# A change to a kernel

A Trainium2 kernel in Tile. Each change is traced through the code before it is run; then its result is given, and at the end why.

## The reference

~~~python
import jax, jax.numpy as jnp
from jax import lax
import numpy as np
D_MODEL = 1024
BATCH = 1
SEQ = 512
DEPTH = 2
CHUNK = 64
N_MIXERS = 2
N_LAYERS_A = (DEPTH + N_MIXERS - 1) // N_MIXERS
N_LAYERS_B = DEPTH // N_MIXERS
CONV_A_WIDTH = 31
CONV_B_WIDTH = 3
N_GROUPS = 4
EXPERTS_PER_GROUP = 8
N_EXPERTS = N_GROUPS * EXPERTS_PER_GROUP
TOP_K = 2
D_EXPERT = D_MODEL // 2
ROUTE_BLOCK = 128
ALPHA = (2.0 * DEPTH) ** 0.25
BETA = (8.0 * DEPTH) ** -0.25
LN_EPS = 1e-5
kernel_name = "hybrid_conv_hmoe_deepnorm_adaln"
def layer_norm(x, g, b):
    xf = x.astype(jnp.float32)
    mu = jnp.mean(xf, axis=-1, keepdims=True)
    var = jnp.mean(jnp.square(xf - mu), axis=-1, keepdims=True)
    y = (xf - mu) * lax.rsqrt(var + LN_EPS)
    return (y * g.astype(jnp.float32) + b.astype(jnp.float32)).astype(x.dtype)
def causal_depthwise_conv(u, w):
    k = w.shape[0]
    return lax.conv_general_dilated(
        u, w[:, None, :].astype(u.dtype), window_strides=(1,), padding=[(k - 1, 0)],
        dimension_numbers=("NWC", "WIO", "NWC"), feature_group_count=u.shape[-1])
def conformer_conv(h, w_in, b_in, w_dw, b_dw, ln_g, ln_b, w_out, b_out):
    a, g = jnp.split(h @ w_in + b_in, 2, axis=-1)
    u = a * jax.nn.sigmoid(g)
    u = causal_depthwise_conv(u, w_dw) + b_dw
    u = jax.nn.silu(layer_norm(u, ln_g, ln_b))
    return u @ w_out + b_out
def short_gated_conv(h, w_in, w_dw, w_out):
    gb, gc, v = jnp.split(h @ w_in, 3, axis=-1)
    u = causal_depthwise_conv(gc * v, w_dw)
    return (gb * u) @ w_out
def hierarchical_moe(h, w_group, b_group, w_router, b_router, w_gate, w_up, w_down):
    bsz, seq, d = h.shape
    t = bsz * seq
    xf = h.reshape(t, d)
    g_logits = (xf @ w_group + b_group).astype(jnp.float32)
    g_probs = jax.nn.softmax(g_logits, axis=-1)
    g_idx = jnp.argmax(g_logits, axis=-1).astype(jnp.int32)
    g_w = jnp.take_along_axis(g_probs, g_idx[:, None], axis=-1)
    e_logits = (xf @ w_router + b_router).astype(jnp.float32).reshape(t, N_GROUPS, EXPERTS_PER_GROUP)
    e_logits = jnp.take_along_axis(e_logits, g_idx[:, None, None], axis=1)[:, 0]
    e_probs = jax.nn.softmax(e_logits, axis=-1)
    top_p, top_e = lax.top_k(e_probs, TOP_K)
    top_p = top_p / jnp.sum(top_p, axis=-1, keepdims=True)
    weights = (g_w * top_p).reshape(-1)
    flat_e = (g_idx[:, None] * EXPERTS_PER_GROUP + top_e.astype(jnp.int32)).reshape(-1)
    n_assign = t * TOP_K
    order = jnp.argsort(flat_e)
    sorted_e = flat_e[order]
    sorted_tok = (order // TOP_K).astype(jnp.int32)
    counts = jnp.zeros((N_EXPERTS,), jnp.int32).at[flat_e].add(1)
    starts = jnp.cumsum(counts) - counts
    padded = (counts + ROUTE_BLOCK - 1) // ROUTE_BLOCK * ROUTE_BLOCK
    pad_ends = jnp.cumsum(padded)
    pad_starts = pad_ends - padded
    dest = pad_starts[sorted_e] + (jnp.arange(n_assign, dtype=jnp.int32) - starts[sorted_e])
    n_slots = n_assign + N_EXPERTS * ROUTE_BLOCK
    n_blocks = n_slots // ROUTE_BLOCK
    slot_tok = jnp.full((n_slots,), t, jnp.int32).at[dest].set(sorted_tok)
    block_start = jnp.arange(n_blocks, dtype=jnp.int32) * ROUTE_BLOCK
    block_e = jnp.minimum(jnp.sum(pad_ends[None, :] <= block_start[:, None], axis=-1), N_EXPERTS - 1)
    x_pad = jnp.concatenate([xf, jnp.zeros((1, d), xf.dtype)], axis=0)
    xb = x_pad[slot_tok].reshape(n_blocks, ROUTE_BLOCK, d)
    def expert_block(args):
        xblk, e = args
        hid = jax.nn.silu(xblk @ w_gate[e]) * (xblk @ w_up[e])
        return hid @ w_down[e]
    yb = lax.map(expert_block, (xb, block_e)).reshape(n_slots, d)
    contrib = weights[order][:, None].astype(xf.dtype) * yb[dest]
    y = jnp.zeros((t, d), xf.dtype).at[sorted_tok].add(contrib)
    return y.reshape(bsz, seq, d)
def setup_inputs(seed: int = 0) -> dict:
    key = jax.random.key(seed)
    ks = jax.random.split(key, 26)
    D, F = D_MODEL, D_EXPERT
    nrm = lambda k, shape, s: jax.random.normal(k, shape, jnp.float32) * s
    return {
        "x": nrm(ks[0], (BATCH, SEQ, D), 1.0),
        "c": nrm(ks[1], (BATCH, D), 1.0),
        "ada_w": nrm(ks[2], (DEPTH, D, 6 * D), 0.5 * D ** -0.5),
        "ada_b": nrm(ks[3], (DEPTH, 6 * D), 0.01),
        "a_w_in": nrm(ks[4], (N_LAYERS_A, D, 2 * D), D ** -0.5),
        "a_b_in": nrm(ks[5], (N_LAYERS_A, 2 * D), 0.01),
        "a_w_dw": nrm(ks[6], (N_LAYERS_A, CONV_A_WIDTH, D), CONV_A_WIDTH ** -0.5),
        "a_b_dw": nrm(ks[7], (N_LAYERS_A, D), 0.01),
        "a_ln_g": 1.0 + nrm(ks[8], (N_LAYERS_A, D), 0.01),
        "a_ln_b": nrm(ks[9], (N_LAYERS_A, D), 0.01),
        "a_w_out": nrm(ks[10], (N_LAYERS_A, D, D), BETA * D ** -0.5),
        "a_b_out": nrm(ks[11], (N_LAYERS_A, D), 0.01),
        "b_w_in": nrm(ks[12], (N_LAYERS_B, D, 3 * D), D ** -0.5),
        "b_w_dw": nrm(ks[13], (N_LAYERS_B, CONV_B_WIDTH, D), CONV_B_WIDTH ** -0.5),
        "b_w_out": nrm(ks[14], (N_LAYERS_B, D, D), BETA * D ** -0.5),
        "mix_ln_g": 1.0 + nrm(ks[15], (DEPTH, D), 0.01),
        "mix_ln_b": nrm(ks[16], (DEPTH, D), 0.01),
        "ffn_ln_g": 1.0 + nrm(ks[17], (DEPTH, D), 0.01),
        "ffn_ln_b": nrm(ks[18], (DEPTH, D), 0.01),
        "r_w_group": nrm(ks[19], (DEPTH, D, N_GROUPS), D ** -0.5),
        "r_b_group": nrm(ks[20], (DEPTH, N_GROUPS), 0.01),
        "r_w_expert": nrm(ks[21], (DEPTH, D, N_EXPERTS), D ** -0.5),
        "r_b_expert": nrm(ks[22], (DEPTH, N_EXPERTS), 0.01),
        "e_w_gate": nrm(ks[23], (DEPTH, N_EXPERTS, D, F), D ** -0.5),
        "e_w_up": nrm(ks[24], (DEPTH, N_EXPERTS, D, F), D ** -0.5),
        "e_w_down": nrm(ks[25], (DEPTH, N_EXPERTS, F, D), BETA * F ** -0.5),
    }
def reference(x, c, ada_w, ada_b, a_w_in, a_b_in, a_w_dw, a_b_dw, a_ln_g, a_ln_b, a_w_out, a_b_out,
              b_w_in, b_w_dw, b_w_out, mix_ln_g, mix_ln_b, ffn_ln_g, ffn_ln_b,
              r_w_group, r_b_group, r_w_expert, r_b_expert, e_w_gate, e_w_up, e_w_down):
    c_act = jax.nn.silu(c)
    for i in range(DEPTH):
        mods = (c_act @ ada_w[i] + ada_b[i])[:, None, :]
        sh_m, sc_m, g_m, sh_f, sc_f, g_f = jnp.split(mods, 6, axis=-1)
        h = x * (1.0 + sc_m) + sh_m
        j = i // N_MIXERS
        if i % N_MIXERS == 0:
            y = conformer_conv(h, a_w_in[j], a_b_in[j], a_w_dw[j], a_b_dw[j],
                               a_ln_g[j], a_ln_b[j], a_w_out[j], a_b_out[j])
        else:
            y = short_gated_conv(h, b_w_in[j], b_w_dw[j], b_w_out[j])
        x = layer_norm(ALPHA * x + (1.0 + g_m) * y, mix_ln_g[i], mix_ln_b[i])
        h = x * (1.0 + sc_f) + sh_f
        y = hierarchical_moe(h, r_w_group[i], r_b_group[i], r_w_expert[i], r_b_expert[i],
                             e_w_gate[i], e_w_up[i], e_w_down[i])
        x = layer_norm(ALPHA * x + (1.0 + g_f) * y, ffn_ln_g[i], ffn_ln_b[i])
    return x
_drawn_inputs = setup_inputs
def setup_inputs(seed=0):
    import zlib
    import numpy as np
    out = dict(_drawn_inputs(seed))
    spreads = {}
    factors = {'a_b_in': 7.358,
     'a_b_dw': 4.652,
     'a_ln_g': 5.368,
     'a_ln_b': 7.573,
     'a_b_out': 3.825,
     'mix_ln_b': 2.744,
     'ffn_ln_g': 2.949,
     'ffn_ln_b': 8.099,
     'r_b_group': 4.645,
     'r_b_expert': 6.759}
    for name, (base, spread) in spreads.items():
        noise = np.random.default_rng([zlib.crc32(name.encode()), seed]).standard_normal(out[name].shape)
        drawn = base * np.exp(spread * noise) if base else spread * noise
        out[name] = __import__('jax').numpy.asarray(drawn.astype(out[name].dtype))
    for name, factor in factors.items():
        out[name] = (out[name] * factor).astype(out[name].dtype)
    return out
~~~

## The kernel

This version passes the check below. Parts that the changes do not touch are left out, as marked.

~~~python
from collections import deque
from contextlib import ExitStack
from itertools import zip_longest
import concourse.bass as bass
import concourse.tile as tile
from concourse import mybir
from concourse._compat import with_exitstack
F32 = mybir.dt.float32
F32R = mybir.dt.float32r
BF = mybir.dt.bfloat16
I32 = mybir.dt.int32
AF = mybir.ActivationFunctionType
OP = mybir.AluOpType
AX = mybir.AxisListType
ET = mybir.EngineType
D = 1024
SEQ = 512
KD = 8
NQ = 4
DEPTH = 2
NE = 32
NG = 4
CAP = 64
TAPS = 31
ALPHA = (2.0 * DEPTH) ** 0.25
EPS = 1e-5
RING = 6
NW2 = 21
LAST = 3
BIG = 1e30
FAR = 4096.0
PASSES = ((2, 2), (1, 1, 1, 1), (4,), (2, 2), (3, 1), (2, 2), (4,), (2, 2), (2, 2), (3, 1), (4,), (2, 2), (2, 2),
          (2, 2), (4,), (1, 1, 1, 1))
NP = len(PASSES)
SLOTS = [n for p in PASSES for n in p]
FIRST = [sum(len(p) for p in PASSES[:g]) for g in range(NP)]
RANKS = [-2, -1] + [0] * (NE - 2)
for _r, _p in enumerate(sorted(range(2, NE), key=lambda p: (-SLOTS[p], p))):
    RANKS[_p] = _r
STEPS = (0, 2, 2, 2, 2, 1, 1, 0)
TAPS_PE = (0, 0, 0, 0, 0, 0, 0, 10)
TAPS_G = (12, 12, 12, 12, 12, 11, 11, 6)
@with_exitstack
def trunk_kernel(ctx: ExitStack, tc: tile.TileContext, x, c, ada_w, ada_b, a_w_in, a_b_in, a_w_dw, a_b_dw,
                 a_ln_g, a_ln_b, a_w_out, a_b_out, b_w_in, b_w_dw, b_w_out, mix_ln_g, mix_ln_b, ffn_ln_g,
                 ffn_ln_b, r_w_group, r_b_group, r_w_expert, r_b_expert, e_w_gate, e_w_up, e_w_down, out,
                 dbg=None, stop=None):
    nc = tc.nc
    sb = ctx.enter_context(tc.tile_pool(name="sb", bufs=1))
    pp = ctx.enter_context(tc.tile_pool(name="pp", bufs=1, space=bass.MemoryType.PSUM))
    ctx.enter_context(tc.manual_schedule())
    V, S, G, PE = nc.vector, nc.scalar, nc.gpsimd, nc.tensor
    def T(shape, dt, tag, bufs=1):
        return sb.tile(shape, dt, name=tag, tag=tag, bufs=bufs)
    def W(shape, dt=F32):
        return sb.tile(shape, dt, name="w2", tag="w2", bufs=NW2)
    def M(shape, dt=F32):
        return sb.tile(shape, dt, name="w4", tag="w4", bufs=4)
    PB = {"a": 4, "b": 2, "c": 2}
    def P(tag, shape=(128, 512)):
        return pp.tile(list(shape), F32, name="p" + tag, tag=tag, bufs=PB[tag])
    def bc(ap, shape):
        return ap.to_broadcast(shape)
    todo, have = deque(), deque()
    state = {"out": 0}
    ids = {}
    def pump(n=RING):
        while todo and state["out"] < n:
            have.append(todo.popleft()())
            state["out"] += 1
    def unit():
        return have.popleft()
    def done(n=1):
        state["out"] -= n
        pump()
    def R(shape):
        return sb.tile(shape, F32, name="ring", tag="ring", bufs=RING)
    def u_ada(i, r, kp):
        def f():
            t = R([128, 2, 2048])
            nc.sync.dma_start(t, ada_w[i, kp * 256:(kp + 1) * 256, r * 2048:(r + 1) * 2048]
                              .rearrange("(k p) n -> p k n", p=128))
            return t
        return f
    def u_ada1(i, v, kq):
        def f():
            t = R([128, 4, D])
            w = ada_w[i, kq * 512:(kq + 1) * 512, v * D:(v + 1) * D].rearrange("(k p) n -> p k n", p=128)
            for z in (slice(0, 3), slice(3, 4)) if kq else (slice(0, 4),):
                nc.sync.dma_start(t[:, z], w[:, z])
            return t
        return f
    def u_ain(q):
        def f():
            t = R([128, KD, 2, 256])
            for h in (1, 0):
                nc.sync.dma_start(t[:, :, h, :], a_w_in[0, :, h * D + q * 256:h * D + q * 256 + 256]
                                  .rearrange("(k p) n -> p k n", p=128))
            return t
        return f
    def u_bin(nb):
        def f():
            t = R([128, 3, KD, 128])
            for z, part in enumerate((1, 2, 0)):
                nc.sync.dma_start(t[:, z], b_w_in[0, :, part * D + nb * 128:part * D + nb * 128 + 128]
                                  .rearrange("(k p) n -> p k n", p=128))
            return t
        return f
    def u_out(w, h):
        def f():
            t = R([128, 4, D])
            nc.sync.dma_start(t, w[h * 512:(h + 1) * 512, :].rearrange("(k p) n -> p k n", p=128))
            return t
        return f
    def experts(i, g):
        if g == 0:
            return [slice(0, 1), slice(1, 2)]
        if (i, g) not in ids:
            ids[i, g] = [bass.ds(nc.values_load(ids[i][:1, p:p + 1], engines=[ET.SP], min_val=0, max_val=NE - 1), 1)
                         for p in range(FIRST[g], FIRST[g] + len(PASSES[g]))]
        return ids[i, g]
    def u_gu(i, g, u):
        def f():
            n = 4 // len(PASSES[g])
            t = R([128, 4 // n, n, 2, 512])
            for s, e in enumerate(experts(i, g)):
                for z, w in enumerate((e_w_gate, e_w_up)):
                    nc.sync.dma_start(t[:, s, :, z, :], w[i, e, u * n * 128:(u + 1) * n * 128, :]
                                      .rearrange("o (k p) n -> p (o k) n", p=128))
            return t
        return f
    def u_dn(i, g, u):
        def f():
            n = 4 // len(PASSES[g])
            t = R([128, 4 // n, n, D])
            for s, e in enumerate(experts(i, g)):
                nc.sync.dma_start(t[:, s], e_w_down[i, e, u * n * 128:(u + 1) * n * 128, :]
                                  .rearrange("o (k p) n -> p (o k) n", p=128))
            return t
        return f
    def q_ada(i, r):
        return [u_ada(i, r, kp) for kp in range(4)]
    todo += [u_ada1(0, 1, 0), u_ada1(0, 1, 1), u_ain(0), u_ada1(0, 0, 0), u_ada1(0, 0, 1)]
    rest = deque(q_ada(0, 1) + q_ada(0, 2) + q_ada(1, 0))
    for nb, n in enumerate(STEPS):
        todo += [u_ain(nb // 2)] if nb and nb % 2 == 0 else []
        todo += [rest.popleft() for _ in range(n)]
    for i in range(DEPTH):
        if i == 1:
            todo += [u_bin(nb) for nb in range(3)] + [u_ada1(1, 4, 0), u_ada1(1, 4, 1)] + [u_bin(nb) for nb in range(3, KD)]
        else:
            todo += list(rest)[:-1]
        todo += [u_out((a_w_out, b_w_out)[i][0], h) for h in range(2)]
        todo += [u_ada1(1, 5, 0), u_ada1(1, 5, 1)] if i else list(rest)[-1:] + q_ada(1, 1)
        for g in range(NP):
            n = len(PASSES[g])
            todo += [u_gu(i, g, u) for u in range(2 * n)] + [u_dn(i, g, u) for u in range(n)]
    rows = [W([128, 128]) for _ in range(5)]
    RC = {}
    def prow(E, t, r, ap):
        n = ap.shape[0]
        E.dma_start(rows[t][r:r + n, :], ap)
        return r + n
    r = prow(nc.sync, 0, 0, c.rearrange("o (r p) -> (o r) p", p=128))
    prow(nc.sync, 0, r, ada_b.rearrange("l (r p) -> (l r) p", p=128))
    X = T([128, NQ, D], F32, "X")
# ... lines 167 to 180 left out
    def half(q, h):
        return X[:, q, h * 512:(h + 1) * 512]
    def load_router(i):
        t = W([128, KD, NG + NE])
        S.dma_start(t[:, :, :NG], r_w_group[i].rearrange("(k p) n -> p k n", p=128))
        S.dma_start(t[:, :, NG:], r_w_expert[i].rearrange("(k p) n -> p k n", p=128))
        return t
    def fold_router(i, rw, aff, off):
        p = P("c")
        for k in range(KD):
            PE.matmul(p[:, :NG + NE], bc(off[:, k:k + 1], [128, 128]), rw[:, k, :], start=k == 0, stop=k == KD - 1)
        V.tensor_add(rb[:, i, :], rb[:, i, :], p[:, :NG + NE])
        V.tensor_mul(rw, rw, bc(aff[:, :, None], [128, KD, NG + NE]))
    IOTA = dict(allow_small_or_imprecise_dtypes=True)
    jp = W([128, 128], I32)
    G.iota(jp, pattern=[[1, 128]], base=0, channel_multiplier=-1)
    ident = T([128, 128], F32, "ident")
    V.tensor_scalar(ident, jp, 0.0, None, op0=OP.is_equal)
    before = T([128, 128], BF, "before")
    V.tensor_scalar(before, jp, 0.0, None, op0=OP.is_gt)
    ones_b = T([128, 128], BF, "ones_b")
    V.memset(ones_b, 1.0)
    mw = W([128, 128])
    V.memset(mw, 1.0 / D)
    few = T([128, 6], F32, "few")
    epst, warm, shb = few[:, 0:1], few[:, 1:2], few[:, 2:6]
    V.memset(epst, EPS)
    U = T([128, KD * SEQ], F32, "RC")
    ut = [U[:, (nb % 4) * 544:(nb % 4) * 544 + TAPS - 1 + SEQ] for nb in range(KD)]
    for nb in range(4):
        G.memset(ut[nb][:, :TAPS - 1], 0.0)
    slot = T([128, 128], F32, "slot")
    G.iota(slot, pattern=[[1, 128]], base=0, channel_multiplier=0, **IOTA)
    rev = T([128, NE], F32, "rev")
    G.iota(rev, pattern=[[-1, NE]], base=NE, channel_multiplier=0, **IOTA)
    lim = T([1, 8], F32, "lim")
    G.iota(lim, pattern=[[CAP, 8]], base=0, channel_multiplier=0, **IOTA)
    ecol = T([NE, 4], F32, "ecol")
    G.iota(ecol[:, 0:1], pattern=[[0, 1]], base=0, channel_multiplier=1, **IOTA)
    V.tensor_scalar(ecol[:, 1:2], ecol[:, 0:1], -1.0, float(NE), op0=OP.mult, op1=OP.add)
    V.tensor_scalar(ecol[:, 2:3], ecol[:, 0:1], 2.0, None, op0=OP.is_ge)
    V.tensor_scalar(ecol[:, 3:4], ecol[:, 0:1], 2.0, 0.0, op0=OP.subtract, op1=OP.min)
# ... lines 223 to 245 left out
    def columns(t, n, dst):
        p = P("b")
        PE.transpose(p[:, :n], rows[t][:n, :], ident[:n, :n])
        V.tensor_copy(dst, p[:, :n])
    def pcol(name, j, n=1):
        return colP[:, RC[name] + j:RC[name] + j + n]
    columns(0, 104, colA)
    cact = T([128, KD], F32, "cact")
    S.activation(cact, colA[:, :KD], AF.Silu)
    cw = W([128, KD, 32])
    V.tensor_copy(cw, bc(cact[:, :, None], [128, KD, 32]))
    mods = [T([128, 48], F32, f"mods{i}") for i in range(DEPTH)]
    class Ada:
        def __init__(self, i, v, tag, n=2):
            self.i, self.v, self.n, self.tag, self.k, self.p = i, v, n, tag, 0, None
        def step(self, n=1):
            for _ in range(n):
                if self.p is None:
                    self.p = P(self.tag, (128, 256 * self.n))
                w = unit()
                c = 256 * self.n
                for kk in range(4 // self.n):
                    for j in range(4):
                        PE.matmul(self.p[32 * j:32 * j + 32, :], cw[:, self.k, :], w[:, kk, j * c:(j + 1) * c],
                                  start=self.k == 0, stop=self.k == KD - 1)
                    self.k += 1
                done()
            return self
        def copy(self):
            self.s = W([128, 256 * self.n])
            S.activation(self.s, self.p, AF.Copy)
            return self
        def finish(self):
            i, s, n = self.i, self.s, 2 * self.n
            q = P(self.tag, (128, 256 * self.n))
            for b in range(n):
                PE.transpose(q[:, b * 128:(b + 1) * 128], s[:, b * 128:(b + 1) * 128], ident)
            o = self.v * 8
            z = slice(o, o + 4 * n)
            V.tensor_add(mods[i][:, z].rearrange("p (j b) -> p b j", b=n),
                         q.rearrange("p (b j r) -> p b j r", b=n, r=32)[:, :, :, 0],
                         colA[:, 8 + i * 48:][:, z].rearrange("p (j b) -> p b j", b=n))
            for v in (1, 2, 4, 5):
                if self.v <= v < self.v + self.n:
                    V.tensor_scalar(mod(i, v), mod(i, v), 1.0, None, op0=OP.add)
    def mod(i, v):
        return mods[i][:, v * 8:v * 8 + 8]
    def affine(g, b, sc, sh):
        a = T([128, KD], F32, "affA", 2)
        o = T([128, KD], F32, "affB", 2)
        V.tensor_mul(a, g, sc)
        V.tensor_mul(o, b, sc)
        V.tensor_add(o, o, sh)
        return a, o
    def row(cols, scale=1.0, tag="b"):
        res = []
        for h in range(2):
            p = P(tag)
            for b in range(4):
                PE.transpose(p[:, b * 128:(b + 1) * 128], bc(cols[:, h * 4 + b:h * 4 + b + 1], [128, 128]), ident)
            res.append(W([128, 512]))
            S.activation(res[h], p, AF.Copy, scale=scale)
        return res
    def split(hi, lo, x, E=None):
        S.activation(hi, x, AF.Copy)
        (E or V).tensor_sub(lo, x, hi.bitcast(F32))
    def mm3(p, ah, al, bh, bl, start, stop):
        PE.matmul(p, ah, bh, start=start, stop=False)
        PE.matmul(p, ah, bl, start=False, stop=False)
        PE.matmul(p, al, bh, start=False, stop=stop)
    def spread(halves, then=None, between=None):
        st = T([128, 2, 6], F32, "bst", 2)
        for h in range(2):
            V.bn_stats(st[:, h, :], halves[h])
            if between and not h:
                between()
        mv = T([128, 4], F32, "mv", 2)
        V.bn_aggr(mv[:, 0:2], st)
        if then:
            then()
        S.activation(mv[:, 2:3], mv[:, 1:2], AF.Sqrt, bias=epst, scale=1.0)
        return mv
    def invert(mv):
        V.reciprocal(mv[:, 2:3], mv[:, 2:3])
        V.tensor_scalar(mv[:, 3:4], mv[:, 0:1], mv[:, 2:3], -1.0, op0=OP.mult, op1=OP.mult)
    def ln(q, then=None):
        mv = spread([half(q, 0), half(q, 1)], then)
        invert(mv)
        for h in range(2):
            if h:
                V.tensor_scalar(half(q, h), half(q, h), mv[:, 2:3], mv[:, 3:4], op0=OP.mult, op1=OP.add)
            else:
                S.activation(half(q, h), half(q, h), AF.Identity, bias=mv[:, 3:4], scale=mv[:, 2:3])
    def to_channels(q, a, o):
        res = []
        for h in range(2):
            p = P("c", (128, 4, 128))
            t = W([128, 4, 128])
            for b in range(4):
                k = h * 4 + b
                PE.transpose(p[:, b, :], X[:, q, k * 128:(k + 1) * 128], ident)
            for b in range(4):
                k = h * 4 + b
                if h == 0:
                    S.activation(t[:, b, :], p[:, b, :], AF.Identity, bias=o[:, k:k + 1], scale=a[:, k:k + 1])
                else:
                    V.tensor_scalar(t[:, b, :], p[:, b, :], a[:, k:k + 1], o[:, k:k + 1], op0=OP.mult, op1=OP.add)
            res.append(t)
        return res
    def scale_rows(q, a, o):
        for h in range(2):
            G.tensor_mul(half(q, h), half(q, h), a[h])
            G.tensor_add(half(q, h), half(q, h), o[h])
    class Out:
        def __init__(self, grow):
            self.w, self.grow, self.ws, self.u, self.ready = [unit(), unit()], grow, {}, {}, -1
        def fold(self, k):
            self.ws[k] = []
            for h in range(2):
                z = self.w[k // 4][:, k % 4, h * 512:(h + 1) * 512]
                G.tensor_mul(z, z, self.grow[h])
                hi = W([128, 512], F32R)
                S.activation(hi, z, AF.Copy)
                self.ws[k].append((hi, W([128, 512], F32R), z))
        def low(self, k):
            self.ready = k
            for hi, lo, z in self.ws[k]:
                V.tensor_sub(lo, z, hi.bitcast(F32))
            if k % 4 == 3:
                done()
        def early(self, k, u):
            t = W([128, 512], F32R), W([128, 512], F32R)
            split(*t, u)
            self.u[k] = t
        def run(self, uT, pre, uh, ul, extra, turn, copies, logits, choose, fill):
            def u(k):
                if k not in self.u:
                    pre(k)
                    S.activation(uh[:, k, :], uT[k // 2][:, k % 2, :], AF.Copy)
            def u_low(k):
                if k not in self.u:
                    V.tensor_sub(ul[:, k, :], uT[k // 2][:, k % 2, :], uh[:, k, :].bitcast(F32))
                    self.u[k] = uh[:, k, :], ul[:, k, :]
            def prod(k, q, halves=(0, 1)):
                qs = slice(q * 128, (q + 1) * 128)
                ukh, ukl = self.u[k]
                for h in halves:
                    mm3(acc[q, h], ukh[:, qs], ukl[:, qs], *self.ws[k][h][:2], start=k == 0, stop=k == KD - 1)
# ... lines 394 to 459 left out
    def columns_of_taps():
        for t, n, dst in ((1, n1, colP), (2, 128, dwc[:, :128]), (3, 120, dwc[:, 128:]), (4, 24, dwb)):
            columns(t, n, dst)
    class Shift:
        def spread(self):
            self.c = W([128, KD, 32])
            V.tensor_copy(self.c, bc(mod(0, 0)[:, :, None], [128, KD, 32]))
        def step(self, w):
            p = P("b", (128, 128))
            for k in range(KD):
                for j in range(4):
                    PE.matmul(p[32 * j:32 * j + 32, :], self.c[:, k, :], w[:, k, j // 2, j % 2 * 128:j % 2 * 128 + 128],
                              start=k == 0, stop=k == KD - 1)
            self.s = W([128, 128])
            S.activation(self.s, p, AF.Copy)
        def finish(self):
            q = P("b", (128, 128))
            PE.transpose(q, self.s, ident)
            V.tensor_add(shb.rearrange("p (h e) -> p h e", h=2), q.rearrange("p (h e r) -> p h e r", h=2, r=32)[:, :, :, 0],
                         pcol("b_in", 0, 16).rearrange("p (h e) -> p h e", h=2)[:, :, :2])
    uT = [M([128, 2, SEQ]) for _ in range(4)]
    vt = [uT[k // 2][:, k % 2, :] for k in range(KD)]
    def conv(nb):
        u = ut[nb]
        def src(j):
            return u[:, j:j + SEQ], dwc[:, j * 8 + nb:j * 8 + nb + 1]
        ne, ng = TAPS_PE[nb], TAPS_G[nb]
# ... lines 487 to 493 left out
        if ne:
            pe = P("a")
            for j in range(ne):
                PE.matmul(pe, diag[nb][j // 4][:, j % 4, :], src(ng + j)[0], start=j == 0, stop=j == ne - 1)
        acc = [P("b"), P("b")]
        for n, j in enumerate(range(ng + ne, TAPS)):
            a, wj = src(j)
            if n == 1 and nb >= 2:
                V.scalar_tensor_tensor(acc[n], a, wj, m0, op0=OP.mult, op1=OP.subtract)
            elif n < 2:
                V.tensor_scalar(acc[n], a, wj, 0.0 if n else pcol("b_dw", nb), op0=OP.mult, op1=OP.add)
            else:
                V.scalar_tensor_tensor(acc[n % 2], a, wj, acc[n % 2], op0=OP.mult, op1=OP.add)
        if nb == KD - 1:
            V.tensor_add(vp, vp, acc[1])
            V.tensor_add(vp, vp, pe)
            V.tensor_add(vt[nb], vp, acc[0])
        else:
            t = W([128, 512])
            V.tensor_copy(t, acc[1])
            V.tensor_add(t, t, acc[0])
            if ne:
                V.tensor_add(t, t, pe)
            G.tensor_add(vt[nb], vp, t)
    diag = {}
    def build_diag(nb):
        diag[nb] = [W([128, 4, 128]) for _ in range(0, TAPS_PE[nb], 4)]
        for j in range(TAPS_PE[nb]):
            t = TAPS_G[nb] + j
            S.activation(diag[nb][j // 4][:, j % 4, :], ident, AF.Copy, scale=dwc[:, t * 8 + nb:t * 8 + nb + 1])
    def moments(k):
        sq = W([128, 512])
        S.activation(sq, vt[k], AF.Square)
        for z, src in enumerate((vt[k], sq)):
            for q in range(NQ):
                PE.matmul(pm[32 * q:32 * q + 32, z, :], mw[:, 32 * q:32 * q + 32], src[:, q * 128:(q + 1) * 128],
                          start=k == 0 and z == 0, stop=k == KD - 1 and z == 1)
    def gate(nb):
        pg, pa = pga[nb]
        b = shb if nb < 2 else pcol("b_in", 0, 16)
        sg = W([128, 512])
        S.activation(sg, pg, AF.Sigmoid, bias=b[:, 2 + nb:3 + nb] if nb < 2 else b[:, 8 + nb:9 + nb], scale=1.0)
        V.scalar_tensor_tensor(ut[nb][:, TAPS - 1:], pa, b[:, nb:nb + 1], sg, op0=OP.add, op1=OP.mult)
    first, share, pga = Ada(0, 0, "b", 1), Shift(), {}
    rounds = [Ada(0, 2, "c"), Ada(0, 4, "c"), Ada(1, 0, "c")]
    full = None
    w = None
    for nb in range(KD):
        if nb % 2 == 0:
            w = unit()
        s = slice((nb % 2) * 128, (nb % 2) * 128 + 128)
        pg, pa = pga[nb] = P("a"), P("a")
        for p, h in ((pg, 1), (pa, 0)):
            for k in range(KD):
                PE.matmul(p, w[:, k, h, s], hT[:, k, :], start=k == 0, stop=k == KD - 1)
                if nb == 1 and h:
                    if k == 1:
                        first.finish()
                        share.spread()
                    elif k == 3:
                        share.step(w)
                    elif k == 6:
                        share.finish()
                        gate(0)
                        conv(0)
            if nb == 0:
                first.step()
                if not h:
                    first.copy()
                    columns_of_taps()
            if h and full:
                full.finish()
                full = None
        if nb == 1:
# ... lines 568 to 571 left out
        if nb % 2 == 1:
            done()
        if nb == 2:
            p = P("c")
            PE.matmul(p, mw, vt[0], start=True, stop=True)
            m0 = W([128, 512])
            S.activation(m0, p, AF.Copy, scale=float(KD))
# ... lines 579 to 582 left out
        if nb == 5:
            build_diag(6)
            build_diag(7)
        if nb:
            conv(nb)
        if nb == 2:
            for k in range(2):
                V.tensor_sub(vt[k], vt[k], m0)
            pm = P("c", (128, 2, 128))
        rounds[0].step(STEPS[nb])
        if rounds[0].k == KD:
            full = rounds.pop(0).copy()
        if nb == 3:
            grow = row(mod(0, 2), tag="a")
            gbc = T([128, KD], F32, "cact")
            V.scalar_tensor_tensor(gbc, pcol("b_out", 0, 8), 1.0 / ALPHA, mod(0, 2), op0=OP.mult, op1=OP.mult)
        if nb == 4:
            gb = row(gbc, tag="a")
    pick = W([128, NQ, 128])
    G.memset(pick, 0.0)
    for q in range(NQ):
        G.memset(pick[32 * q:32 * q + 1, q, :], 1.0)
    moments(KD - 3)
    moments(KD - 2)
    rnd = rounds[0]
    moments(KD - 1)
    S.activation(warm, epst, AF.Sqrt)
    mm = W([128, 4, 128])
    S.activation(mm[:, 0], pm[:, 0], AF.Square)
# ... lines 612 to 615 left out
    V.reciprocal(mm[:, 2], mm[:, 2])
    V.scalar_tensor_tensor(mm[:, 3], mm[:, 1], -1.0, mm[:, 2], op0=OP.mult, op1=OP.mult)
    rnd.step()
    aff, off = affine(pcol("mg", 0, 8), pcol("mb", 0, 8), mod(0, 4), mod(0, 3))
    res = Out(grow)
    res.fold(0)
    rsb = [W([128, 512]) for _ in range(2)]
    for z in range(2):
        pr = P("a")
        for q in range(NQ):
            PE.matmul(pr[:, q * 128:(q + 1) * 128], pick[:, q, :], mm[:, 2 + z], start=True, stop=True)
        if z:
            V.tensor_copy(rsb[z], pr)
        else:
            S.activation(rsb[z], pr, AF.Copy)
    fold_router(0, rw, aff, off)
    rnd.step()
    def add_bias(q):
        for h in range(2):
            G.tensor_add(half(q, h), half(q, h), gb[h])
    def conv_norm(k):
        V.tensor_mul(vt[k], vt[k], rsb[0])
        V.tensor_add(vt[k], vt[k], rsb[1])
        S.activation(vt[k], vt[k], AF.Silu, bias=pcol("ln_b", k), scale=pcol("ln_g", k))
    pre = conv_norm
    for i in range(DEPTH):
        small = W([128, 512])
        def part(o, *shape):
            n = 1
            for d in shape:
                n *= d
            t = small[:, o:o + n]
            return t if len(shape) == 1 else t.rearrange("p (a b) -> p a b", a=shape[0])
        go, ge = part(144, NQ, NG), part(160, NQ, NG)
        m1, m2, w1, kk = [part(176 + 16 * n, NQ, NG) for n in range(4)]
        gm, gw, kg = [part(240 + 4 * n, NQ) for n in range(3)]
        O = T([128, NQ, NE], BF, "r_O")
        rest = T([128, NQ], F32, "rest")
        nh, nl = T([128, KD, SEQ], F32R, "RB"), T([128, KD, SEQ], F32R, "RC")
        flex = Ada(1, 5, "c", 1) if i else Ada(1, 2, "c")
        hr = {}
        def turn(q):
            hr[q] = [P("b", (128, 4, 128)) for _ in range(2)]
            for k in range(KD):
                PE.transpose(hr[q][k // 4][:, k % 4, :], X[:, q, k * 128:(k + 1) * 128], ident)
        def copies(q):
            for h in range(2):
                t = W([128, 4, 128])
                if h and q == NQ - 1:
                    V.tensor_copy(t, hr[q][h])
                else:
                    S.activation(t, hr[q][h], AF.Copy)
                hr[q][h] = t
        def logits(q):
            p = P("a")
            for k in range(KD):
                PE.matmul(p[:, :3 * (NG + NE)].rearrange("p (r n) -> p r n", r=3), hr[q][k // 4][:, k % 4, :],
                          bc(rw[:, k, None, :], [128, 3, NG + NE]), start=k == 0, stop=k == KD - 1)
            V.tensor_add(Lg[:, q, :], p[:, :NG], rb[:, i, :NG])
            V.tensor_add(Ew[:, q, :], p[:, NG:NG + NE], rb[:, i, NG:])
# ... lines 676 to 678 left out
        Fl = lambda t: t.rearrange("p a b -> p (a b)")
        def first_max(dst, m, src, kk):
            sh = list(src.shape)
            V.tensor_reduce(m, src, axis=AX.X, op=OP.max)
            yield
            V.tensor_tensor(dst, src, bc(m[:, :, None], sh), op=OP.is_equal)
            yield
            V.tensor_mul(dst, dst, bc(rev[:, None, NE - sh[2]:], sh))
            yield
            V.tensor_reduce(kk, dst, axis=AX.X, op=OP.max)
            yield
            V.tensor_tensor(dst, dst, bc(kk[:, :, None], sh), op=OP.is_equal)
        def choose():
            for _ in zip_longest(first_max(e1, Fl(m1), El, Fl(kk)), first_max(go, gm, Lg, kg)):
                pass
            V.scalar_tensor_tensor(Ew, o1, -BIG, Ew, op0=OP.mult, op1=OP.add)
            for _ in first_max(e2, Fl(m2), El, Fl(kk)):
                pass
            V.tensor_add(O, o1, o2)
            V.tensor_mul(by_group(O), by_group(O), bc(go[:, :, :, None], [128, NQ, NG, NE // NG]))
        def by_group(t):
            return t.rearrange("p q (g e) -> p q g e", g=NG)
        res.run(uT, pre, nh, nl, None if i else add_bias, turn, copies, logits, choose, flex)
        for q in range(NQ):
            qs = slice(q * 128, (q + 1) * 128)
# ... lines 704 to 716 left out
        VW = W([128, 2, NQ, NE])
        V.scalar_tensor_tensor(VW[:, 0], pos[:, :, :NE], FAR, O, op0=OP.add, op1=OP.mult)
        V.tensor_scalar(VW[:, 0], VW[:, 0], -FAR, None, op0=OP.add)
        def hits(dst, e):
            V.tensor_tensor(dst, bc(slot[:, None, :dst.shape[2]], dst.shape), bc(e[:, :, None], dst.shape),
                            op=OP.is_equal)
        def onehot(t, g, at):
            o = s = 0
            while s < len(PASSES[g]):
                n = PASSES[g].count(PASSES[g][s])
                c = 32 * PASSES[g][s]
                e = FIRST[g] + s
                sh = [128, t.shape[1], n, c]
                V.tensor_tensor(t[:, :, o:o + n * c].rearrange("p q (n c) -> p q n c", c=c),
                                bc(slot[:, None, None, :c], sh), bc(at[:, :, e:e + n, None], sh), op=OP.is_equal)
                s += n
                o += n * c
        def single(g, at, dt):
            t = W([128, NQ, 128], dt)
            onehot(t, g, at)
            return t, None
        def pair(Q, at):
            if Q == NP // 2:
                return single(NP - 1, at, F32R)
            t = [W([128, 2, 256], F32R) for _ in range(2)]
            for h in range(2):
                for j in range(2):
                    onehot(t[h][:, :, j * 128:j * 128 + 128], 2 * Q - 1 + j, at[:, 2 * h:2 * h + 2])
            return t
        def oh(Q, q, j=None):
            if ohs[Q][1] is None:
                return ohs[Q][0][:, q, :]
            r = ohs[Q][q // 2][:, q % 2, :]
            return r if j is None else r[:, j * 128:j * 128 + 128]
        def xe(Q, k, j=None):
            r = xes[Q][k // 4][:, k % 4, :]
            return r if j is None or Q % (NP // 2) == 0 else r[:, j * 128:j * 128 + 128]
# ... lines 754 to 785 left out
        def by_expert(z):
            p = P("a")
            for q in range(NQ):
                PE.transpose(p[:NE, q * 128:(q + 1) * 128], VW[:, z, q, :], ident)
            t = W([NE, 512])
            S.activation(t, p[:NE, :], AF.Copy)
            return t
        def by_place(t, tag):
            p = P("a", (128, NQ, 128))
            for q in range(NQ):
                PE.matmul(p[:, q, :NE], t[:, q * 128:(q + 1) * 128], perm, start=True, stop=True)
            d = T([128, NQ, NE], F32, tag)
            V.tensor_copy(d, p[:, :, :NE])
            return d
# ... lines 800 to 815 left out
        V.tensor_reduce(gw, ge, axis=AX.X, op=OP.add)
        V.reciprocal(gw, gw)
        V.tensor_scalar(w1, m2, 1.0, None, op0=OP.add)
# ... lines 819 to 825 left out
        def counts():
            nbs = W([1, NE + 1])
            V.tensor_reduce(nbs[:, :NE], nbf[:, 1], axis=AX.X, op=OP.add)
            V.tensor_reduce(nbs[:, NE:], nbs[:, :NE], axis=AX.X, op=OP.max)
            V.tensor_copy(nbi, nbs)
        def cmat(ohq, C=None):
            p = P("c")
            for q in range(NQ):
                PE.transpose(p[:, q * 128:(q + 1) * 128], ohq(q), ident)
            if C is None:
                C = W([128, 512], F32R)
            S.activation(C, p, AF.Copy)
            return C
        def slot_weights(ohq, e, kind):
            n = len(kind)
            p = P("c")
            for q in range(NQ):
                PE.matmul(p[:, :n], ohq(q), Wd[:, q, e:e + n], start=q == 0, stop=q == NQ - 1)
            w = T([128, 5], F32, "ws", 4)
            if n == 1:
                V.tensor_copy(w[:, 4:5], p[:, :1])
            else:
                V.scalar_tensor_tensor(w[:, :n], p[:, :n], 1.0, side[kind], op0=OP.mult, op1=OP.mult,
                                       accum_out=w[:, 4:5])
            return w[:, 4:5]
        def add_out(q, d, p):
            V.tensor_add(half(q, d), half(q, d), p)
        def combine(pend, j):
            if pend is not None:
                C, ys = pend
                q, d = divmod(j, 2)
                p = P("b")
                for z in range(2):
                    PE.matmul(p, C[:, q * 128:(q + 1) * 128], ys[d][z], start=z == 0, stop=z == 1)
                add_out(q, d, p)
        def block(e, rest, eid, tiles):
            (C, yh, yl, oh), (xa, xb), ox, wt = tiles
            t = oh.rearrange("p (q c) -> p q c", q=NQ)
# ... lines 864 to 912 left out
        def blocks(j):
            return nc.values_load(nbi[:1, j:j + 1], min_val=0, max_val=SEQ // CAP)
# ... lines 915 to 929 left out
        def residual(q, tag):
            sums[q] = [P(tag), P(tag)]
            for d in range(2):
                PE.matmul(sums[q][d], ident, half(q, d), start=True, stop=False)
        pend = None
        for g, kind in enumerate(PASSES):
# ... lines 936 to 946 left out
            for k in range(KD):
# ... lines 948 to 976 left out
                if k == 5 and g:
                    ws = slot_weights(ohq, FIRST[g], kind)
                    C = cmat(ohq)
# ... lines 980 to 985 left out
            def ahead(n):
                if Q < NP // 2:
                    first = g == max(0, 2 * Q - 1)
                    if first and n == 0:
                        xes.append([M([128, 4, 256]) if Q + 1 < NP // 2 else W([128, 4, 128]) for _ in range(2)])
                    for k0 in (2 * n,) if Q == 0 else (4 * j + 2 * n,):
                        gather(Q + 1, k0)
# ... lines 993 to 1000 left out
            for f in range(4):
# ... lines 1002 to 1010 left out
                if f % per == per - 1:
                    done()
                    if g == 0:
                        if f < per:
                            GF = row(mod(i, 5))
# ... lines 1016 to 1018 left out
                            C = cmat(ohq)
# ... lines 1020 to 1025 left out
            for d in range(2):
                V.scalar_tensor_tensor(ys[d], pd[d], ws, GF[d], op0=OP.mult, op1=OP.mult)
            for d in range(2):
                y = W([128, 512], F32R), W([128, 512], F32R)
                split(*y, ys[d])
                ys[d] = y
            pend = (C, ys)
            if j == 1 and Q + 2 <= NP // 2:
                ohs.append(pair(Q + 2, Vd))
        if dbg is not None and stop == f"moe{i}":
            for j in range(8):
                combine(pend, j)
# ... lines 1038 to 1041 left out
        def total(q):
            for d in range(2):
                for z in range(2):
                    PE.matmul(sums[q][d], C[:, q * 128:(q + 1) * 128], ys[d][z], start=False, stop=z == 1)
        if i == DEPTH - 1:
            for n in range(NQ + 1):
# ... lines 1048 to 1056 left out
                for h in range(2):
                    t = half(q, h)
                    if h == 0 or q == NQ - 1:
                        V.scalar_tensor_tensor(t, sums[q][h], mv[:, 0:1], arow[h], op0=OP.subtract, op1=OP.mult)
                        V.scalar_tensor_tensor(t, t, mv[:, 2:3], brow[h], op0=OP.mult, op1=OP.add)
                    else:
                        S.activation(t, sums[q][h], AF.Identity, bias=mv[:, 3:4], scale=mv[:, 2:3])
                        G.tensor_mul(t, t, arow[h])
                        G.tensor_add(t, t, brow[h])
                    nc.sync.dma_start(out[0, q * 128:(q + 1) * 128, h * 512:(h + 1) * 512], t)
            break
        aff, off = nxt_aff
        hh = T([128, KD, SEQ], F32R, "RB")
        hl = T([128, KD, SEQ], F32R, "RC")
        uT = [M([128, 2, SEQ]) for _ in range(4)]
        rnd = Ada(1, 4, "c", 1)
        def channels(q):
            ch[q] = to_channels(q, aff, off)
        def parts_of(q):
            qs = slice(q * 128, (q + 1) * 128)
            for h, t in enumerate(ch[q]):
                split(hh[:, 4 * h:4 * h + 4, qs], hl[:, 4 * h:4 * h + 4, qs], t, G)
        def weights(w, parts, E=None):
            res = []
            for z, h in parts:
                s = W([128, 4, 128], F32R), W([128, 4, 128], F32R)
                split(*s, w[:, z, 4 * h:4 * h + 4, :], E)
                res.append(s)
            return res
        def products(z, qs):
            for k in range(KD):
                wh, wl = ws[2 * z + k // 4]
                mm3(pw[z][:, qs], wh[:, k % 4, :], wl[:, k % 4, :], hh[:, k, qs], hl[:, k, qs], start=k == 0,
                    stop=k == KD - 1)
        parts = [(z, h) for z in range(3) for h in range(2)]
        ch, pw, ws = {}, [], []
        w = unit()
        def normalize(q):
            mv = mvs[q]
            invert(mv)
            for h in range(2):
                S.activation(half(q, h), sums[q][h], AF.Identity, bias=mv[:, 3:4], scale=mv[:, 2:3])
        def plain(z, q):
            if z == len(pw):
                pw.append(P("a"))
            for k in range(KD):
                PE.matmul(pw[z][:, q * 128:(q + 1) * 128], w[:, z, k, :], ch[q][k // 4][:, k % 4, :], start=k == 0,
                          stop=k == KD - 1)
# ... lines 1105 to 1135 left out
        plain(1, 3)
        plain(2, 3)
        done()
        for nb in range(KD):
            if nb:
                ws = nxt
                pw = [P("a") for _ in range(3)]
                for z in range(3):
                    products(z, slice(0, 512))
            if nb + 1 < KD:
                nxt = weights(unit(), parts)
                done()
            if nb == 1:
                rnd.step(2).copy()
            if nb == 1:
                arow, brow = row(pcol("fg", 0, 8), tag="b"), row(pcol("fb", 0, 8), tag="b")
                for q in range(NQ):
                    scale_rows(q, arow, brow)
            if nb == 2:
                rnd.finish()
            if nb == 3:
                grow = row(mod(1, 2), tag="c")
            if nb == KD - 2:
                rw = load_router(1)
            if nb == KD - 1:
                aff, off = affine(pcol("mg", 8, 8), pcol("mb", 8, 8), mod(1, 4), mod(1, 3))
                fold_router(1, rw, aff, off)
                res = Out(grow)
                for k in range(2):
                    res.fold(k)
                    res.low(k)
                    res.early(k, uT[0][:, k, :])
# ... lines 1168 to 1171 left out
            t = W([128, 512])
            V.tensor_scalar(t, u, dwb[:, 16 + nb:17 + nb], None, op0=OP.mult)
            for j in (1, 2):
                V.scalar_tensor_tensor(t[:, j:], u[:, :SEQ - j], dwb[:, (2 - j) * 8 + nb:(2 - j) * 8 + nb + 1], t[:, j:],
                                       op0=OP.mult, op1=OP.add)
            V.tensor_mul(uT[nb // 2][:, nb % 2, :], t, pw[2])
        pre = lambda k: None
_INS = ['x', 'c', 'ada_w', 'ada_b', 'a_w_in', 'a_b_in', 'a_w_dw', 'a_b_dw', 'a_ln_g', 'a_ln_b', 'a_w_out', 'a_b_out',
        'b_w_in', 'b_w_dw', 'b_w_out', 'mix_ln_g', 'mix_ln_b', 'ffn_ln_g', 'ffn_ln_b', 'r_w_group', 'r_b_group',
        'r_w_expert', 'r_b_expert', 'e_w_gate', 'e_w_up', 'e_w_down']
_OUTS = [((1, 512, 1024), 'float32')]
def kernel(**inputs):
# ... lines 1184 to 1190 left out
    for name in _INS:
        a = _np.ascontiguousarray(inputs[name])
        arrays[f"in_{name}_dram"] = a
        args.append(nc.dram_tensor(f"in_{name}_dram", a.shape, _mybir.dt.from_np(a.dtype), kind="ExternalInput").ap())
    for i, (shape, dtype) in enumerate(_OUTS):
        dt = _mybir.dt.from_np(_np.dtype(dtype))
        args.append(nc.dram_tensor(f"out_{i}_dram", shape, dt, kind="ExternalOutput").ap())
# ... lines 1198 to 1203 left out
~~~

## The check

Each version is built for the chip and then run in the instruction-level simulator with its race detector on. The run must end, and the outputs must be finite and agree with the reference within bounds. A version can fail by a data race, a semaphore race, a deadlock, NaN or inf, wrong values, a read of memory that it has not written, or a refusal by the build. The simulator fills memory that was never written with NaN and refuses most reads of bytes that still belong to an earlier tile. Tile gives a tile its slot at its first write; tiles of one tag take their slots in the order in which the code first writes them, while other ready work may be reordered; a deadlock over slots is found when the kernel is built. The race detector takes semaphore waits and drains, with what follows from them, as order. Queue order serves between TensorE's matmuls and transposes, except in the row-tile case below; on another engine it does not order a compute instruction's write after an earlier compute instruction's read, whatever the distance. It also counts as data races, when nothing orders them, two engines on one PSUM bank and 32-partition quadrant, reads included; two matmuls from different row tiles of one tiling mode into one bank and quadrant; and two Pool instructions in which different Q7 cores both read or both write the same 16 partitions, the cores being counted from each operand's start partition. A wait on an engine's compute instruction covers its earlier compute instructions. Most reads of SBUF or PSUM bytes last written under another tensor's name are refused, padding included.

## Change 1, to the kernel above

~~~diff
--- before.py
+++ after.py
@@ -37,7 +37,7 @@
 RANKS = [-2, -1] + [0] * (NE - 2)
 for _r, _p in enumerate(sorted(range(2, NE), key=lambda p: (-SLOTS[p], p))):
     RANKS[_p] = _r
-STEPS = (0, 2, 2, 2, 2, 1, 1, 0)
+STEPS = (0, 1, 1, 1, 1, 1, 1, 0)
 TAPS_PE = (0, 0, 0, 0, 0, 0, 0, 10)
 TAPS_G = (12, 12, 12, 12, 12, 11, 11, 6)
 @with_exitstack
@@ -141,17 +141,19 @@
     def q_ada(i, r):
         return [u_ada(i, r, kp) for kp in range(4)]
     todo += [u_ada1(0, 1, 0), u_ada1(0, 1, 1), u_ain(0), u_ada1(0, 0, 0), u_ada1(0, 0, 1)]
-    rest = deque(q_ada(0, 1) + q_ada(0, 2) + q_ada(1, 0))
+    rest = deque(q_ada(0, 1) + [u_ada1(0, v, kq) for v in (4, 5) for kq in range(2)])
     for nb, n in enumerate(STEPS):
         todo += [u_ain(nb // 2)] if nb and nb % 2 == 0 else []
         todo += [rest.popleft() for _ in range(n)]
     for i in range(DEPTH):
         if i == 1:
-            todo += [u_bin(nb) for nb in range(3)] + [u_ada1(1, 4, 0), u_ada1(1, 4, 1)] + [u_bin(nb) for nb in range(3, KD)]
+            todo += [u_bin(nb) for nb in range(2)]
+            for nb in range(2, KD):
+                todo += [u_bin(nb), u_ada1(1, 1 + nb // 2, nb % 2)]
         else:
             todo += list(rest)[:-1]
         todo += [u_out((a_w_out, b_w_out)[i][0], h) for h in range(2)]
-        todo += [u_ada1(1, 5, 0), u_ada1(1, 5, 1)] if i else list(rest)[-1:] + q_ada(1, 1)
+        todo += [u_ada1(1, 5, 0), u_ada1(1, 5, 1)] if i else list(rest)[-1:] + q_ada(1, 0)
         for g in range(NP):
             n = len(PASSES[g])
             todo += [u_gu(i, g, u) for u in range(2 * n)] + [u_dn(i, g, u) for u in range(n)]
@@ -202,6 +204,8 @@
     V.memset(ones_b, 1.0)
     mw = W([128, 128])
     V.memset(mw, 1.0 / D)
+    ones = T([128, 32], F32, "ones")
+    V.memset(ones, 1.0)
     few = T([128, 6], F32, "few")
     epst, warm, shb = few[:, 0:1], few[:, 1:2], few[:, 2:6]
     V.memset(epst, EPS)
@@ -288,6 +292,28 @@
             for v in (1, 2, 4, 5):
                 if self.v <= v < self.v + self.n:
                     V.tensor_scalar(mod(i, v), mod(i, v), 1.0, None, op0=OP.add)
+    class AdaV(Ada):
+        def __init__(self, i, v, tag, acc):
+            super().__init__(i, v, tag, 1)
+            self.acc = acc
+        def step(self):
+            w = unit()
+            for kk in range(4):
+                for h in range(2):
+                    src, a = w[:, kk, h * 512:(h + 1) * 512], self.acc[h]
+                    if self.k == 0:
+                        V.tensor_scalar(a, src, cact[:, :1], None, op0=OP.mult)
+                    else:
+                        V.scalar_tensor_tensor(a, src, cact[:, self.k:self.k + 1], a, op0=OP.mult, op1=OP.add)
+                self.k += 1
+            done()
+            return self
+        def copy(self):
+            self.p = P(self.tag, (128, 256))
+            for j in range(4):
+                PE.matmul(self.p[32 * j:32 * j + 32, :], ones, self.acc[j // 2][:, j % 2 * 256:j % 2 * 256 + 256],
+                          start=True, stop=True)
+            return super().copy()
     def mod(i, v):
         return mods[i][:, v * 8:v * 8 + 8]
     def affine(g, b, sc, sh):
@@ -535,7 +561,7 @@
         S.activation(sg, pg, AF.Sigmoid, bias=b[:, 2 + nb:3 + nb] if nb < 2 else b[:, 8 + nb:9 + nb], scale=1.0)
         V.scalar_tensor_tensor(ut[nb][:, TAPS - 1:], pa, b[:, nb:nb + 1], sg, op0=OP.add, op1=OP.mult)
     first, share, pga = Ada(0, 0, "b", 1), Shift(), {}
-    rounds = [Ada(0, 2, "c"), Ada(0, 4, "c"), Ada(1, 0, "c")]
+    rounds = [Ada(0, 2, "c"), Ada(0, 4, "c", 1), Ada(0, 5, "c", 1)]
     full = None
     w = None
     for nb in range(KD):
@@ -592,11 +618,11 @@
         rounds[0].step(STEPS[nb])
         if rounds[0].k == KD:
             full = rounds.pop(0).copy()
-        if nb == 3:
+        if nb == 5:
             grow = row(mod(0, 2), tag="a")
-            gbc = T([128, KD], F32, "cact")
+            gbc = T([128, KD], F32, "gbc")
             V.scalar_tensor_tensor(gbc, pcol("b_out", 0, 8), 1.0 / ALPHA, mod(0, 2), op0=OP.mult, op1=OP.mult)
-        if nb == 4:
+        if nb == 6:
             gb = row(gbc, tag="a")
     pick = W([128, NQ, 128])
     G.memset(pick, 0.0)
@@ -652,7 +678,7 @@
         O = T([128, NQ, NE], BF, "r_O")
         rest = T([128, NQ], F32, "rest")
         nh, nl = T([128, KD, SEQ], F32R, "RB"), T([128, KD, SEQ], F32R, "RC")
-        flex = Ada(1, 5, "c", 1) if i else Ada(1, 2, "c")
+        flex = Ada(1, 5, "c", 1) if i else Ada(1, 0, "c")
         hr = {}
         def turn(q):
             hr[q] = [P("b", (128, 4, 128)) for _ in range(2)]
@@ -1069,7 +1095,6 @@
         hh = T([128, KD, SEQ], F32R, "RB")
         hl = T([128, KD, SEQ], F32R, "RC")
         uT = [M([128, 2, SEQ]) for _ in range(4)]
-        rnd = Ada(1, 4, "c", 1)
         def channels(q):
             ch[q] = to_channels(q, aff, off)
         def parts_of(q):
@@ -1145,14 +1170,16 @@
             if nb + 1 < KD:
                 nxt = weights(unit(), parts)
                 done()
-            if nb == 1:
-                rnd.step(2).copy()
+            if 0 < nb < KD - 1:
+                if nb % 2:
+                    rnd = AdaV(1, 2 + nb // 2, "c", [W([128, 512]) for _ in range(2)])
+                rnd.step()
             if nb == 1:
                 arow, brow = row(pcol("fg", 0, 8), tag="b"), row(pcol("fb", 0, 8), tag="b")
                 for q in range(NQ):
                     scale_rows(q, arow, brow)
-            if nb == 2:
-                rnd.finish()
+            if nb > 1 and nb % 2:
+                rnd.copy().finish()
             if nb == 3:
                 grow = row(mod(1, 2), tag="c")
             if nb == KD - 2:
~~~

### Trace

1. Hunks in order.
- `STEPS`: sum falls from 10 to 6.
- `rest`: now `q_ada(0, 1)` plus four `u_ada1` units, 8 units instead of 12.
- Layer 1 `todo`: b0, b1, then b2 to b7 each followed by `u_ada1(1, 1 + nb // 2, nb % 2)`; layer 0 ends with `q_ada(1, 0)`. Tag "ring", 6 slots.
- New SBUF tile `ones` [128, 32].
- New class `AdaV`: VectorE accumulates into two "w2" tiles, four fp32 matmuls into a "c" PSUM tile.
- `rounds`: `Ada(0, 2)`, `Ada(0, 4, n=1)`, `Ada(0, 5, n=1)`.
- `grow` and `gbc` move from nb 3 to 5, `gb` from 4 to 6; `gbc` gets its own tag.
- `flex` for layer 0 becomes `Ada(1, 0, "c")`.
- `rnd = Ada(1, 4, "c", 1)` is removed; the layer 1 loop steps and finishes three `AdaV`; `if nb == 3: grow = row(mod(1, 2), tag="c")` is unchanged.

2. Does the layer 0 queue match its consumers? The queue after the first five units is: nb1 r1.0; nb2 ain1, r1.1; nb3 r1.2; nb4 ain2, r1.3; nb5 (0,4,0); nb6 ain3, (0,4,1). Two units of `rest` remain, as before (12 − 10 = 2, now 8 − 6 = 2): (0,5,0), two `u_out`, (0,5,1), then `q_ada(1, 0)`. The loop takes `w = unit()` at even nb before `rounds[0].step(STEPS[nb])`, the same order. `Ada(0, 2)` gains 2 in k per step and reaches 8 at nb4. `Ada(0, 4, "c", 1)` gains 4 per step, reads `w[:, kk, j*256:(j+1)*256]` of a [128, 4, 1024] unit, and reaches 8 at nb6. At nb7 `rounds[0]` is `Ada(0, 5)`, `step(0)` does nothing and k = 0. After the loop `rnd.step()`, `Out(grow)` (two units), `rnd.step()` take the four units in queue order. Shapes agree.

3. Are the layer 0 mods written before they are read? `full` from nb4 is finished in nb5 by `if h and full: full.finish()`, ahead of `if nb == 5: grow = row(mod(0, 2))`. That writes columns 16 to 31, v = 2 and 3. `Ada(0, 4)` is copied at nb6 and finished in nb7, ahead of `affine(..., mod(0, 4), mod(0, 3))`. The finish of `rnd` for v = 5 lies in left-out lines; `mod(0, 5)` is read at `GF = row(mod(i, 5))` in the first expert pass. `gb = row(gbc)` at nb6 follows `gbc` at nb5.

4. Tag "cact". `AdaV.step` reads `cact` in layer 1. With `gbc` on tag "gbc", nothing printed takes that single slot, so `cact` keeps its bytes. The rename closes this.

5. PSUM tag "c" in layer 0, 2 slots. `pm` is allocated at nb2 but first written in `moments`, whose early calls are left out (lines 579 to 582). `Ada.p` for round 0 lives nb1 to nb4, `q` briefly in nb5, round 1's `p` from nb5 to nb6. Only one Ada tile is live at a time beside `pm`, except p (nb2) for `m0`, which is short-lived and precedes `pm`. After the loop: `pm`, `rnd.p`, then `fold_router`'s `P("c")`, written after `pm`'s last readers. No cycle shows.

6. Tag "w2", 21 slots. `m0`, `mw`, `cw`, `rw`, `grow` and `gb` are long-lived; `grow` and `gb` now start later, which lowers pressure in layer 0. `cw` must live until the last `Ada`, `Ada(1, 5)`, unchanged.

7. Layer 1 mods. `flex = Ada(1, 0, "c")` takes `q_ada(1, 0)` and gives v = 0 and 1. These feed `nxt_aff`, built in left-out lines. Previously v = 0, 1 came from `rnd` earlier and `flex` gave v = 2, 3. The finish of `flex` and the place of `nxt_aff` are left out, so their order is not settled here.

8. Layer 1 queue against the loop. `w = unit()` takes b0. nb0: b1. nb1: b2, then new `AdaV(1, 2)` steps on (1, 1+1=2, 0). nb2: b3, step on (1,2,1), k = 8. nb3: b4, then `nb % 2` is true, so `rnd = AdaV(1, 2 + 1 = 3, ...)` replaces the object, step on (1,3,0). nb4: b5, (1,3,1). nb5: b6, new `AdaV(1, 4)`, (1,4,0). nb6: b7, (1,4,1). nb7: no step. The unit order matches the queue.

9. Which object does `if nb > 1 and nb % 2: rnd.copy().finish()` act on? It fires at nb 3, 5, 7.
- nb2: `nb % 2` is 0, so `AdaV(1, 2)` with k = 8 is not finished.
- nb3: `rnd` has been rebound earlier in the same trip to `AdaV(1, 3)`, with k = 4. It is copied and finished half summed; columns 24 to 31 of `mods[1]` get a partial sum. nb4 adds to accumulators that nobody reads again.
- nb5: `AdaV(1, 4)` with k = 4 is finished half summed, columns 32 to 39.
- nb7: `AdaV(1, 4)` with k = 8 is finished again, now correct; the add overwrites from `q` and `colA`, then adds 1 once.
So `AdaV(1, 2)` is never finished and v = 3 is wrong.

10. Who writes `mods[1][:, 16:24]`? `finish` writes `slice(o, o + 4 * n)` with `o = v * 8` and `n = 2 * self.n`. `flex` covers 0 to 15, `AdaV(1, 3)` 24 to 31, `AdaV(1, 4)` 32 to 39, `Ada(1, 5)` 40 to 47. The former writer of 16 to 31, `Ada(1, 2, "c")`, is gone. `mods1` has its own tag with one slot. At nb3 `grow = row(mod(1, 2), tag="c")` issues `PE.transpose(..., bc(cols[:, 0:1], [128, 128]), ident)` on column 16, which no printed instruction has written. This is a read of unwritten memory on every schedule. If the read were carried through as NaN, `grow` would poison `res.fold` and the output.

11. Can the build stop earlier on slots? In the layer 1 loop `weights` allocates 12 "w2" tiles per trip, and `ws` and `nxt` overlap. The tiles of `nxt` are written while `products` reads `ws`, and they wait only for those matmuls, which need nothing later. Live after `products`: 12 `nxt`, `cw`, 2 accumulators, 4 `arow`/`brow` at nb1, 2 `grow` from nb3, `t`, one `self.s`, at nb6 `rw`. At nb1: 12 + 1 + 2 + 4 = 19, plus `u` or `t` 20 to 21, and the rows free after `scale_rows`. At nb3: 12 + 1 + 2 + 1 + 2 + 2 = 20. At nb6: 12 + 1 + 2 + 2 + 1 + 2 = 20. At nb7 `nxt` is freed by `products` before the folds. Tiles held from left-out lines are unknown, so the margin is thin but no deadlock shows. The abandoned accumulators release after their last write.

12. Legality of `AdaV`. `tensor_scalar` and `scalar_tensor_tensor` take fp32 SBUF inputs, all starting at partition 0, with an fp32 pointer scalar. The first step writes both halves at k = 0 before any accumulate reads them. The matmul has lhsT `ones` [128, 32], rhs [128, 256], output at partitions 32j, one quadrant each with `start=True`; these are column tiles, which the Trainium skill (PSUM — Partial Sum Buffer) allows in one bank. Column block j is `j // 2 * 512 + j % 2 * 256`, equal to j·256, as `finish` expects. Reads at nb3 are ordered against nb4's writes by Tile. `ones` adds 128 bytes and `gbc` 32 bytes per partition; the total cannot be formed.

13. Weighing. Certain: `mod(1, 2)` is read at nb3 with no writer (step 10); certain but later: the half-summed `mod(1, 3)` used at nb7. Possible only: a "w2" slot deadlock, an SBUF overflow, or the unseen order of `nxt_aff`. The unwritten read is met before any output is compared. The version should fail at the transpose in `row(mod(1, 2), tag="c")`, most likely reported as a read of never-written memory, with NaN as the second possibility.

Verdict before the run: it reads memory that it has not written, or goes out of bounds (chance of passing: 2 in 100).

### Result

The version produced NaN or inf.

~~~text
NonfiniteError: pc_12026 has 65536 nan elements, 100%
~~~

## Trying a fix

Steps 9 and 10 found it: `pc_12026` is a "c" PSUM tile whose 65536 elements are 128 × 512, `row(mod(1, 2), tag="c")`, all NaN from unwritten columns. The parity in `if nb > 1 and nb % 2` must select trips where `rnd.k` is 8, which also mends v = 3.

~~~diff
--- before.py
+++ after.py
@@ -1179,5 +1179,5 @@
                 for q in range(NQ):
                     scale_rows(q, arow, brow)
-            if nb > 1 and nb % 2:
+            if nb > 1 and nb % 2 == 0:
                 rnd.copy().finish()
             if nb == 3:
~~~

Trips 2, 4 and 6 now finish v = 2, 3 and 4, each after its second unit, so `grow` at trip 3 and `affine` at trip 7 read written, complete columns. Accumulators die at the copy, so "w2" holds no more than in the version that built; `p` and `q` take the two "c" slots in turn. What remains is a fault behind left-out lines, such as where `flex` or v = 5 of layer 0 is finished, which the NaN may have hidden. Chance of passing: 88 in 100.

The patched version passed the check.

The run confirms that finishing on trips 2, 4 and 6 passes the check; the patched version was not run on a chip. It is a cure: each `AdaV` is finished at k = 8 before its columns are read. It gives up no part of the change, only the chance that a finish falls one trip after its last step. Another place to mend is above the rebinding of `rnd`, keeping odd trips. The passing run showed no fault in the left-out lines.

## Why change 1 failed

The deciding rule is Python name binding in the code: `rnd = AdaV(1, 2 + nb // 2, ...)` drops the object of the trip before, and a finish below it sees only the new one. The other rule is the simulator's NaN fill of unwritten memory; `mods1` has its own tag, so no earlier tile owns those bytes. Before the change, `flex = Ada(1, 2, "c")` covered columns 16 to 31.

By the code, a chip would scale `b_w_out` by leftover SBUF bytes and give wrong output (not run).

The trace in hindsight. Steps 9 and 10 decided it, and both hold. Step 13 ranked NaN second, behind a reported read of never-written memory, and the verdict followed it; the message reports the unwritten read as NaN. It names the PSUM tile and not `mods1`, so the stop was not a refusal at the first read of `mods1`. Step 1 is false where it says that the loop finishes three `AdaV`: as step 9 shows, it finishes only two of them, and `AdaV(1, 2)` never. The half-summed `mod(1, 3)` (k = 4) is gone from the patched version too. Steps 3, 5, 7, 11 and 12 rested partly on left-out lines. The patched version's pass settles their doubts for these inputs: the `nxt_aff` order, "w2" and "c" slots, and SBUF space.

To carry over. When a loop rebinds an accumulator object on some trips and finishes it on the same trips, run the trips in statement order and note which object and what k the finish sees. Then list the writer of every column slice that a later line reads.
